# A change to a kernel

A Trainium2 kernel in Tile. Each change is traced through the code before it is run; then its result is given, and at the end why.

## The inputs

From the reference program:

~~~python
D_MODEL = 1024
BATCH = 1
SEQ = 1024
DEPTH = 2
N_MIXERS = 2
N_ATTN_LAYERS = (DEPTH + 1) // 2
N_POOL_LAYERS = DEPTH // 2
N_HEADS = 8
HEAD_DIM = D_MODEL // (2 * N_HEADS)
V_DIM = 2 * HEAD_DIM
QK_WIDTH = 2 * N_HEADS * HEAD_DIM
ROT_DIM = HEAD_DIM // 4
ROPE_THETA = 500000.0
Q_BLOCK = 128
SUBLN_EPS = 1e-5
POOL_WINDOWS = (2, 4, 8, 16)
N_POOL_GROUPS = len(POOL_WINDOWS)
POOL_GROUP_DIM = D_MODEL // N_POOL_GROUPS
N_GROUPS = 4
EXPERTS_PER_GROUP = 8
N_EXPERTS = N_GROUPS * EXPERTS_PER_GROUP
TOP_K = 2
D_EXPERT = D_MODEL // 2
MOE_BLOCK = 128
ROUTER_BIAS_SCALE = 0.01
DEEPNORM_ALPHA = (2 * DEPTH) ** 0.25
DEEPNORM_BETA = (8 * DEPTH) ** -0.25
LN_EPS = 1e-5
CHUNK = 64
EPS = 1e-6
ROPE_THETA_2 = 10000.0
RET_HEADS = 4
RET_HEAD_DIM = 64
RET_WIDTH = RET_HEADS * RET_HEAD_DIM
MLA_HEADS = 8
MLA_NOPE = 64
MLA_ROPE = 32
MLA_V = 64
MLA_WIDTH = MLA_HEADS * MLA_V
MLA_Q_RANK = 256
MLA_KV_RANK = 128
GLA_HEADS = 4
GLA_DK = 32
GLA_DV = 64
GLA_KWIDTH = GLA_HEADS * GLA_DK
def setup_inputs(seed=0):
    out = dict(first_inputs(seed))
    for name, value in second_inputs(seed + 1).items():
        if name != "x":
            out[name + "_2"] = value
    return out
def setup_inputs(seed=0):
    import zlib
    import numpy as np
    out = dict(_drawn_inputs(seed))
    spreads = {}
    factors = {'attn_lk1': 3.566,
     'attn_lq2': 4.2,
     'attn_sub_g': 4.379,
     'pool_scale': 6.112,
     'moe_b_grp_router': 6.973,
     'moe_b_exp_router': 5.045,
     'norm_w_2': 6.9,
     'ada_b_2': 2.87,
     'mla_q_norm_2': 8.0,
     'w_uq_2': 2.723,
     'mla_kv_norm_2': 8.0,
     'gla_b_g2_2': 8.0,
     'gla_norm_2': 8.0,
     'final_norm_2': 2.874}
    for name, (base, spread) in spreads.items():
        noise = np.random.default_rng([zlib.crc32(name.encode()), seed]).standard_normal(out[name].shape)
        drawn = base * np.exp(spread * noise) if base else spread * noise
        out[name] = jnp.asarray(drawn.astype(out[name].dtype))
    for name, factor in factors.items():
        out[name] = (out[name] * factor).astype(out[name].dtype)
    return out
~~~

## The kernel

This version passes the check below. Parts that the changes do not touch are left out, as marked.

~~~python
import math
from contextlib import ExitStack
import numpy as np
import concourse.bass as bass
import concourse.tile as tile
from concourse import mybir
from concourse.bass import ds
F32 = mybir.dt.float32
F32R = mybir.dt.float32r
BF16 = mybir.dt.bfloat16
I32 = mybir.dt.int32
AF = mybir.ActivationFunctionType
# ... lines 13 to 15 left out
S = 1024
D = 1024
P = 128
NT = S // P
KD = D // P
NH = 8
def host_consts():
    c = {}
    f = np.float32
    c["ident"] = np.eye(P, dtype=f)
# ... lines 26 to 53 left out
    same = ch[:, None] == ch[None, :]
    c["gmask"] = np.stack([(i[None, :] >= i[:, None]) & same, (i[None, :] < i[:, None]) & same], 1).astype(f)
    c["qmask"] = np.where(ch[None, :] > ch[:, None], f(-2.0 ** 100), f(0)).astype(f)
    return c
class Ctx:
    def __init__(self, tc, a):
        self.tc, self.nc, self.a = tc, tc.nc, a
        self.n = 0
    def name(self, s):
        self.n += 1
        return f"{s}_{self.n}"
    def split(self, src, hi, lo, lo_eng=None):
        self.nc.scalar.activation(hi, src, AF.Copy)
        (lo_eng or self.nc.vector).tensor_tensor(lo, src, hi.bitcast(F32), op=ALU.subtract)
    def mm3(self, out, wh, wl, xh, xl, start, stop):
        mm = self.nc.tensor.matmul
# ... lines 70 to 88 stand in the diff
        hi, lo = w[:, 0], w[:, 1]
        for j in range(0, a, a // steps):
            k = slice(j, j + a // steps)
            self.split(raw[:, k], hi[:, k], lo[:, k], lo_eng)
        return hi, lo
    def rsqrt(self, pool, v, shape):
# ... lines 95 to 120 stand in the diff
        return w[:, 0], w[:, 1]
def phase_qkv(g, x_in, v_sb, fill):
    tc, nc, a = g.tc, g.nc, g.a
    w_qkv = a["attn_w_qkv"][0]
    qd, kd = a["qd"], a["kd"]
    with tc.tile_pool(name="p1", bufs=1) as p1, tc.tile_pool(name="p1w", bufs=2) as pw, \
         tc.tile_pool(name="p1ps", bufs=2, space=PSUM) as ps:
        xh = p1.tile([P, KD, S], F32R, name="xh")
        xl = p1.tile([P, KD, S], F32R, name="xl")
        piece = lambda c0: g.load_raw(w_qkv[:, c0:c0 + 256].rearrange("(k p) c -> p k c", p=P), pw, "wraw")
        for t in range(NT):
            if t == 2:
# ... lines 133 to 139 stand in the diff
            for wi, dst in ((0, qd), (1, kd)):
                c0 = wi * D + b * 256
                raw, first = piece(c0) if first is None else first, None
                wh = pw.tile([P, 2, KD, P], F32R, tag="whi", name=g.name("whi"))
                wl = pw.tile([P, 2, KD, P], F32R, tag="wlo", name=g.name("wlo"))
                rv = raw.rearrange("p k (hm j d) -> p j k hm d", hm=4, d=8)
                for j in range(4):
                    g.split(rv[:, j], wh[:, 0].rearrange("p k (j hm d) -> p j k hm d", j=4, d=8)[:, j],
                            wl[:, 0].rearrange("p k (j hm d) -> p j k hm d", j=4, d=8)[:, j])
                g.split(raw.rearrange("p k (hm d) -> p k hm d", hm=4)[:, :, :, 32:64],
                        wh[:, 1].rearrange("p k (hm d) -> p k hm d", hm=4), wl[:, 1].rearrange("p k (hm d) -> p k hm d", hm=4))
                fhl = [[pw.tile([P, S], F32R, tag=tag, name=g.name(tag)) for tag in ("fh", "fl")] for m in range(2)]
                for half in range(2):
                    for m, (fh, fl) in enumerate(fhl):
                        acc = ps.tile([P, 512], F32, tag="acc", name=g.name("acc"), bufs=4)
                        sl = slice(half * 512, half * 512 + 512)
                        for k in range(KD):
                            g.mm3(acc, wh[:, m, k], wl[:, m, k], xh[:, k, sl], xl[:, k, sl], k == 0, k == KD - 1)
# ... lines 158 to 167 left out
                        if wi == 0:
                            nc.scalar.activation(fh[:, sl], f, AF.Copy, scale=0.125)
                            nc.vector.scalar_tensor_tensor(fl[:, sl], f, 0.125, fh[:, sl].bitcast(F32), op0=ALU.mult, op1=ALU.subtract)
                        else:
                            g.split(f, fh[:, sl], fl[:, sl])
                for m, (fh, fl) in enumerate(fhl):
                    for part, src in ((0, fh), (1, fl)):
                        d4 = dst[4 * b:4 * b + 4, part]
                        if m == 0:
                            for j in range(4):
                                nc.sync.dma_start(d4[:, j * 8:j * 8 + 8, :], src[j * 32:j * 32 + 32].bitcast(F32))
                        else:
                            nc.sync.dma_start(d4[:, 32:64, :], src.bitcast(F32))
                fill(3 * b + wi, pw, ps)
            c0 = 2 * D + b * 256
            raw = piece(c0)
            wh, wl = (pw.tile([P, KD, 256], F32R, tag=tag, name=g.name(tag)) for tag in ("whi", "wlo"))
            g.split(raw, wh, wl)
            for t in range(NT):
                acc = ps.tile([P, 512], F32, tag="acc", name=g.name("acc"), bufs=4)
                for k in range(KD):
                    g.mm3(acc[:, :256], xh[:, k, t * P:t * P + P], xl[:, k, t * P:t * P + P], wh[:, k], wl[:, k], k == 0, k == KD - 1)
                nc.scalar.activation(v_sb[b][:, t], acc[:, :256], AF.Copy)
            fill(3 * b + 2, pw, ps)
class Attention:
# ... lines 193 to 196 left out
    def lambdas(self, pc):
# ... lines 198 to 202 left out
        for j, nm in enumerate(("attn_lq1", "attn_lk1", "attn_lq2", "attn_lk2")):
# ... lines 204 to 217 left out
        nc.vector.tensor_copy(self.idb, g.ident)
# ... lines 219 to 223 left out
    def load(self, h):
        g, nc, a = self.g, self.g.nc, self.g.a
        qk = self.qk[h] = []
        for m in range(2):
            r = 2 * h + m
            q, kh, kl = (self.pk[h % 2].tile([P, S], F32R, tag=f"{n}{m}", name=g.name(n)) for n in ("q", "kh", "kl"))
            nc.sync.dma_start(q.bitcast(F32), a["qd"][r].rearrange("s d t -> (s d) t"))
            for half in range(2):
                nc.sync.dma_start(kh[64 * half:64 * half + 64].bitcast(F32), a["kd"][r, 0])
                nc.sync.dma_start(kl[64 * half:64 * half + 64].bitcast(F32), a["kd"][r, 1])
            qk.append((q, kh, kl))
    def tile(self):
        return self.PS.tile([P, S], F32, tag="S", name=self.g.name("S"), bufs=3)
    def scores(self, h, i):
# ... lines 238 to 246 left out
        else:
            s_m = [self.tile() for _ in range(2)]
# ... lines 249 to 264 left out
        for m in range(2):
            p = pp.tile([P, 512 if small else S], F32, tag=f"p{m}{sz}", name=g.name("p"), bufs=2 if m else 3)
            nc.scalar.activation(p[:, :n], s_m[m][:, :n], AF.Exp, bias=mx[:, m:m + 1], accum_out=sm[m])
            p_m.append(p)
# ... lines 269 to 275 left out
    def turn(self, p, i):
        g, nc = self.g, self.g.nc
        pT = []
        for j0 in range(0, i + 1, 4):
            n = min(4, i + 1 - j0)
            s = self.half()
            for j in range(n):
                nc.tensor.transpose(s[:, j * P:j * P + P], p[:, (j0 + j) * P:(j0 + j) * P + P], g.ident)
# ... lines 284 to 288 left out
            pT.append(x)
# ... lines 290 to 299 left out
    def norm(self, h):
# ... lines 301 to 314 left out
        G.tensor_tensor(r0, self.s0.pop(h), g.mone, op=ALU.pow)
# ... lines 316 to 321 left out
    def norm_last(self, k):
        g, nc, pp, B = self.g, self.g.nc, self.pp, self.g.nc.vector
        h, two = NH - 1, slice(k, NT - k, NT - 1 - 2 * k)
# ... lines 325 to 334 left out
        tp = self.half().rearrange("p (k d) -> p k d", d=P)
        for j in range(2):
            nc.tensor.transpose(tp[:, j], o[:, j], g.ident)
        nc.scalar.activation(self.oT[:, h].rearrange("p (k d) -> p k d", d=P)[:, two], tp[:, 0:2], AF.Copy, scale=self.sub_g)
    def turn_out(self, h):
        nc, o = self.g.nc, self.oraw.pop(h)
        tp = self.tile()
        for k in range(NT):
            nc.tensor.transpose(tp[:, k * P:k * P + P], o[:, k], self.g.ident)
        nc.scalar.activation(self.oT[:, h], tp, AF.Copy, scale=self.sub_g)
    def run(self, oT, fill):
        g, tc = self.g, self.g.tc
        self.oT = oT
        with tc.tile_pool(name="p2k", bufs=1) as pk, tc.tile_pool(name="p2c", bufs=1) as pc, tc.tile_pool(name="p2p", bufs=2) as self.pp, \
             tc.tile_pool(name="p2ps", bufs=4, space=PSUM) as self.PS:
            self.pk.append(pk)
# ... lines 351 to 354 left out
            for n in range(4 * NH + 2):
                for kind, step, lag in order:
# ... lines 357 to 361 left out
                    if step == 0:
                        if kind == "long" and k == 0:
                            if h + 1 < NH:
                                self.load(h + 1)
# ... lines 366 to 371 left out
                    else:
                        self.out(st.pop((kind, u)), h, i)
# ... lines 374 to 386 left out
def layer_norm(g, pool, z, dst, gb, eps=1e-5):
# ... lines 388 to 397 left out
    for c in range(2):
        sl = slice(c * 512, c * 512 + 512)
# ... lines 400 to 409 left out
    rs = g.rsqrt(pool, v, [P, 1])
    sh = pool.tile([P, 1], F32, tag="ln_sh", name=g.name("sh"))
    nc.vector.scalar_tensor_tensor(sh, mv[:, 0:1], -1.0, rs, op0=ALU.mult, op1=ALU.mult)
    return rs, sh
def norm_apply(g, z, stats, gb):
    nc = g.nc
    rs, sh = stats
    nc.scalar.activation(z, z, AF.Identity, scale=rs, bias=sh)
    nc.vector.tensor_mul(z, z, gb[:, 0])
    nc.gpsimd.tensor_tensor(z, z, gb[:, 1], op=ALU.add)
def load_gb(g, pool, tag, layer, n):
    gb = pool.tile([P, 2, D], F32, tag=tag, name=g.name("gb"))
    for j, a in enumerate((g.a["ln_g"], g.a["ln_b"])):
# ... lines 423 to 428 stand in the diff
        self.wr = pool.tile([P, KD, 36], F32, tag="wr", name=g.name("wr"))
        nc.sync.dma_start(self.wr[:, :, 0:4], a["moe_w_grp_router"][layer].rearrange("(k p) c -> p k c", p=P))
        nc.sync.dma_start(self.wr[:, :, 4:36], a["moe_w_exp_router"][layer].rearrange("(k p) c -> p k c", p=P))
        self.br = pool.tile([P, 36], F32, tag="br", name=g.name("br"))
        nc.sync.dma_start(self.br[:, 0:4], a["moe_b_grp_router"][layer:layer + 1].broadcast_to([P, 4]))
# ... lines 434 to 455 stand in the diff
        hv = self.h[t].rearrange("p (k d) -> p k d", d=P)
        for q in range(2):
            tp = ps.tile([P, 4, P], F32, tag="tp", name=g.name("tp"))
            for k in range(4):
                nc.tensor.transpose(tp[:, k], hv[:, 4 * q + k], g.ident)
            nc.scalar.activation(hT[:, 4 * q:4 * q + 4], tp, AF.Copy)
        nc.scalar.dma_start(self.hd[t * P:(t + 1) * P], self.h[t])
        return hT
    def logits(self, t, hT, ps):
        g, nc = self.g, self.g.nc
        lp = ps.tile([P, 512], F32, tag="tp", name=g.name("lp"))
        for k in range(KD):
            nc.tensor.matmul(lp[:, :36], hT[:, k], self.wr[:, k], start=k == 0, stop=k == KD - 1)
# ... lines 469 to 472 left out
    def temp(self, pool, lead, T, trail, n, dt=F32):
        lead, trail = tuple(lead), tuple(trail)
        x = pool.tile([P, math.prod(lead + (4,) + trail)], dt, tag="t_" + n, name=self.g.name(n))
        shape = lead + (T,) + trail
        names = [f"d{j}" for j in range(len(shape))]
        return x[:, 0:math.prod(shape)].rearrange(f"p ({' '.join(names)}) -> p {' '.join(names)}", **dict(zip(names, shape)))
    def onehot(self, pool, src, n, tab, tag):
        g, nc, T = self.g, self.g.nc, src.shape[1]
        mx = self.temp(pool, (), T, (), tag + "mx")
        nc.vector.tensor_reduce(mx, src, axis=AX.X, op=ALU.max)
        oh = self.temp(pool, (), T, (n,), tag + "oh")
        nc.vector.tensor_tensor(oh, src, mx[:, :, None].broadcast_to([P, T, n]), op=ALU.is_equal)
# ... lines 485 to 489 left out
    def route(self, t0, t1, pool, ps):
        g, nc = self.g, self.g.nc
        T, B = t1 - t0, nc.vector
        ts = slice(t0, t1)
        lg = self.lg[:, ts]
        if t0 == 0:
# ... lines 496 to 500 left out
            self.sg = pool.tile([P, 2, 32], F32, name=g.name("sg"))
            self.sums(ps, "tb", bufs=2)
        t_ = lambda a, b, n, dt=F32: self.temp(pool, a, T, b, n, dt)
        bc = lambda ap, shape: ap.broadcast_to(shape)
# ... lines 505 to 519 left out
        for s in range(1, t1):
            lo = max(s, t0)
            nc.tensor.matmul(pos[:, lo - t0:T], g.ones_bf, self.M[:, lo - s:t1 - s], start=False, stop=s == t1 - 1)
# ... lines 523 to 526 left out
        if t1 == NT:
            self.slots()
# ... lines 529 to 558 left out
    def windows(self, pool, t0, t1):
        g, B, T, ts = self.g, self.g.nc.vector, t1 - t0, slice(t0, t1)
        Bm = self.temp(pool, (2,), T, (3, 32), "Bm")
        for k in range(2):
            shape = [P, T, 2, 32]
            B.tensor_tensor(Bm[:, k, :, 0:2], self.OH[:, k, ts, None, :].broadcast_to(shape),
                            g.tcode[:, k, ts, :, None].broadcast_to(shape), op=ALU.mult)
        A = self.temp(pool, (2,), T, (P,), "A")
        shape = [P, 2, T, P]
        B.tensor_tensor(A, g.iota[:, None, None, :].broadcast_to(shape), self.pos[:, :, ts, None].broadcast_to(shape), op=ALU.is_equal)
# ... lines 569 to 576 left out
        for k in range(2):
            for t in range(t0, t1):
                self.g.nc.tensor.matmul(out, A[:, k, t - t0], Bm[:, k, t - t0], start=k + t == 0, stop=k == 1 and t == NT - 1)
    def slots(self):
        self.g.nc.vector.tensor_scalar(self.idx, self.tb, 2.0 * S, None, op0=ALU.add)
    def slot_gates(self):
        B = self.g.nc.vector
        B.tensor_copy(self.sg[:, 0], self.tg[:, 0])
        B.tensor_scalar(self.sg[:, 1], self.tb[:, 1], -1.0 * S, ALPHA, op0=ALU.is_lt, op1=ALU.mult)
    def gather(self, xg, idx):
        self.g.nc.gpsimd.indirect_dma_start(out=xg, out_offset=None, in_=self.hd,
            in_offset=bass.IndirectOffsetOnAxis(ap=idx, axis=0), bounds_check=S - 1, oob_is_err=False)
    def x_t(self, xg, pool, ps):
# ... lines 590 to 596 stand in the diff
        acc = [ps.tile([P, 512], F32, tag=f"acc{j}", name=g.name("gu")) for j in range(2)]
        for kb in range(2):
            if kb == 1 and between is not None:
                between()
            for j, w in enumerate((wg, wu)):
# ... lines 602 to 608 stand in the diff
        sg = pool.tile([P, 512], F32, tag="sgu", name=g.name("sgu"))
        nc.scalar.activation(sg, acc[0], AF.Silu)
        nc.vector.tensor_mul(sg, sg, acc[1])
        return sg
    def turn_mid(self, sg, pool, ps):
        g, nc = self.g, self.g.nc
# ... lines 615 to 638 stand in the diff
                                          bounds_check=2 * S - 1, oob_is_err=False)
        if no_dep is not None:
            for o in no_dep:
                g.tc.declare_no_dep(st.ins, o.ins, reason="other rows")
            no_dep.append(st)
    def run(self, xgs, ahead):
        g, nc, tc, a, l = self.g, self.g.nc, self.g.tc, self.g.a, self.l
        wg, wu, wd = a["moe_w_gate"][l], a["moe_w_up"][l], a["moe_w_down"][l]
        near = dict(reuse_waits="tile")
        with tc.tile_pool(name=g.name("moe"), bufs=2, **near) as pool, tc.tile_pool(name=g.name("moeps"), bufs=2, space=PSUM, **near) as ps:
            for x in xgs:
                nc.gpsimd.memset(x, 0.0)
            no_dep = []
            buf = lambda e: xgs[e % 4]
            down = lambda e, mid: self.down(None, mid, buf(e), self.sg[:, :, e:e + 1], self.idx[:, 1, e:e + 1], pool, ps, no_dep)
            gather = lambda e: self.gather(buf(e), self.idx[:, 0, e:e + 1])
            for e in range(3):
# ... lines 656 to 667 stand in the diff
                    gather(e + 3)
                sg = nsg
            down(31, self.turn_mid(sg, pool, ps))
        spare = ahead()
        with tc.tile_pool(name=g.name("more"), bufs=1, **near) as pool, tc.tile_pool(name=g.name("moreps"), bufs=1, space=PSUM, **near) as ps:
            self.wp = OnePiece(g, *spare)
            nr = nc.values_load(self.nround[0:1, 0:1], min_val=0, max_val=7, skip_runtime_bounds_check_because="a count of comparisons")
            with tc.For_i(0, nr, 1):
                xg = pool.tile([P, D], F32, tag="xg", name=g.name("xg"))
                nc.gpsimd.memset(xg, 0.0)
                nc.vector.tensor_scalar(self.pos, self.pos, -float(P), None, op0=ALU.add)
                self.sums(ps, "tb", bufs=2)
                for t0 in (0, 4):
                    self.gates(self.windows(self.rt, t0, t0 + 4), t0, t0 + 4)
                self.slots()
                self.slot_gates()
                with tc.For_i(0, 32, 1) as e:
# ... lines 685 to 687 left out
                    nc.vector.tensor_copy(gc, self.sg[:, :, ds(e, 1)])
                    self.gather(xg, ic[:, 0])
                    x = self.x_t(xg, pool, ps)
                    one = lambda w: w[ds(e, 1)].rearrange("o r c -> (o r) c")
                    sg = self.gate_up(one(wg), one(wu), x, pool, ps)
                    self.down(one(wd), self.turn_mid(sg, pool, ps), xg, gc, ic[:, 1], pool, ps, None)
# ... lines 694 to 698 left out
def consts(g, pool, tmp):
    nc, a = g.nc, g.a
    g.ident = pool.tile([P, P], F32, name="ident")
    nc.sync.dma_start(g.ident, a["ident"])
# ... lines 703 to 720 left out
def proj_piece(w, j):
    n, kb = divmod(j, 2)
    return w[kb * 512:kb * 512 + 512, n * 512:n * 512 + 512].rearrange("(k p) c -> p k c", p=P)
def proj_ln(g, W, act, order, late, h, gb, moe, released, fill=None, first=None):
# ... lines 725 to 727 left out
    with tc.tile_pool(name=g.name("pl"), **near) as pool, tc.tile_pool(name=g.name("plps"), space=PSUM, **near) as ps:
        def cut(t):
            if t == 0 and first is not None:
                ah, al = first[:, 0], first[:, 1]
            else:
                ah, al = (pool.tile([P, KD, P], F32R, tag=tag, name=g.name(tag)) for tag in ("ah", "al"))
            n = KD // len(act)
            for ks in firsts if t == 0 else (order,):
                for j in range(len(act)):
                    k = [x for x in ks if x // n == j]
                    if k:
                        k0, k1 = min(k), max(k) + 1
                        with tc.high_priority(100) if t == 0 and first is not None else ExitStack():
                            g.split(act[j][:, k0 - j * n:k1 - j * n, t * P:t * P + P], ah[:, k0:k1], al[:, k0:k1])
            return ah, al
        def mm(acc, a, n, ks):
            for k in ks:
                wh, wl = W[2 * n + k // 4]
                g.mm3(acc, a[0][:, k], a[1][:, k], wh[:, k % 4], wl[:, k % 4], k == order[0], k == order[-1])
        a = cut(0)
        for t in range(NT):
            z = h[t]
            acc = [ps.tile([P, 512], F32, tag=f"acc{n}", name=g.name("acc"), bufs=1) for n in range(2)]
            nxt = cut(t + 1) if t + 1 < NT else None
# ... lines 752 to 767 left out
            a = nxt
            if fill is not None:
                fill(t, pool)
        moe.logits(NT - 1, moe.turn(NT - 1, ps, pool), ps)
def t_gemm(g, wh, wl, col, xh, xl, acc, nk=KD):
    for k in range(nk):
        g.mm3(acc, wh[:, k, col:col + P], wl[:, k, col:col + P], xh[:, k], xl[:, k], k == 0, k == nk - 1)
class Pooling:
    order = (3, 2, 1, 0)
    def __init__(self, g, wp, H, R):
        self.g, self.wp, self.H, self.R = g, wp, H, R
    def load(self, gi, tag):
        a = self.g.a
        return self.g.load_raw(a["pool_w_grp"][0].rearrange("g (c p) d -> p (g c) d", p=P) if gi is None else
                            a["pool_w_in"][0][:, gi * 256:gi * 256 + 256].rearrange("(k p) c -> p k c", p=P), self.R, tag)
    def start(self):
        self.ws = [self.wp.split(self.load(gi, tag)) for gi, tag in zip(self.order, ("r4", "r5"))]
# ... lines 785 to 788 left out
        acc = ps.tile([P, 512], F32, tag="acc", name=g.name("acc"))
# ... lines 790 to 805 left out
    def group(self, gi, ps):
        g, nc = self.g, self.g.nc
        ph, pl = (self.R.tile([P, 2, S], F32R, tag=tag, name=g.name("ph")) for tag in ("r6", "r7"))
        for m in range(2):
            g.split(self.chunk(gi, m), ph[:, m], pl[:, m])
        gh, gl = (x[:, 2 * gi:2 * gi + 2] for x in self.wg)
        for m in range(2):
            for half in range(2):
                acc = ps.tile([P, 512], F32, tag="acc", name=g.name("acc"))
                sl = slice(half * 512, half * 512 + 512)
                t_gemm(g, gh, gl, m * P, ph[:, :, sl], pl[:, :, sl], acc, 2)
                nc.scalar.activation(self.chunk(gi, m)[:, sl], acc, AF.Copy, scale=self.ls[:, 2 * gi + m:2 * gi + m + 1])
    def run(self, x, pool, ps, last_load, after):
        g, nc, a = self.g, self.g.nc, self.g.a
        with g.tc.issue_after(last_load):
            raws = [self.load(self.order[2], "r7"), self.load(None, "r5")]
        self.mavg = pool.tile([P, 4, 16], F32, name="mavg")
        nc.sync.dma_start(self.mavg, a["mavg"])
        self.ls = pool.tile([P, KD], F32, name="ls")
        nc.sync.dma_start(self.ls, a["pool_scale"].rearrange("o (k p) -> p (o k)", p=P))
        self.y = [self.H.tile([P, 4, S], F32, tag="wcut", name=g.name("yT")) for _ in range(2)]
        jm = [(j, m) for j in range(2) for m in range(2)]
        acc = [ps.tile([P, 512], F32, tag="acc", name=g.name("acc")) for _ in jm]
        for part in range(2):
            sl = slice(part * 256, part * 256 + 256)
            for (j, m), c in zip(jm, acc):
                t_gemm(g, *self.ws[j], m * P, *(y[:, :, sl] for y in x[0]), c[:, sl])
        for (j, m), c in zip(jm, acc):
# ... lines 834 to 837 left out
        w, self.wg = (self.wp.split(raw) for raw in raws)
        raw = self.load(self.order[3], "r4")
        for j in (2, 3):
# ... lines 841 to 844 left out
            if j == 2:
                w = self.wp.split(raw)
# ... lines 847 to 851 left out
def mod_rows(g, layer, blk, pool, buf, state):
    nc, a = g.nc, g.a
    if "c" not in state:
        c = pool.tile([P, KD], F32, tag="c", name="c_raw", bufs=1)
        nc.sync.dma_start(c, a["c_2"].rearrange("o (k p) -> p (o k)", p=P))
        ce = pool.tile([P, KD], F32, tag="ce", name="c_exp", bufs=1)
        nc.scalar.activation(ce, c, AF.Exp, scale=-1.0)
# ... lines 859 to 865 left out
    sl = slice(blk * 512, blk * 512 + 512)
    s = pool.tile([P, 512], F32, tag="adas", name=g.name("adas"))
    for kb in range(4):
        w = buf().rearrange("p (k c) -> p k c", k=2)
        nc.sync.dma_start(w, a["ada_w_2"][layer, kb * 256:kb * 256 + 256, sl].rearrange("(k p) c -> p k c", p=P))
        for k in range(2):
            ck = c[:, 2 * kb + k:2 * kb + k + 1]
            if kb + k == 0:
# ... lines 874 to 877 left out
def mod_store(g, md, pool, ps, state):
# ... lines 879 to 881 left out
    layer, sl, s = state.pop("sum")
    acc = ps.tile([P, 512], F32, tag="tp", name=g.name("mod"))
# ... lines 884 to 888 left out
def rope_tables(g, pool, rd, part):
# ... lines 890 to 894 left out
    sl = slice(part * n, part * n + n)
# ... lines 896 to 899 left out
    for j in range(2):
# ... lines 901 to 910 left out
        nc.scalar.activation(cs[:, 0], an, AF.Sin, scale=0.5)
# ... lines 912 to 916 left out
class Second:
# ... lines 918 to 922 left out
    def h(self, shape, dtype=F32):
        return self.H.tile(shape, dtype, tag="wcut", name=self.g.name("h"))
    def r(self, j, shape, dtype=F32):
        return self.R.tile(shape, dtype, tag=f"r{j}", name=self.g.name("r"))
    def load_mod(self, l, pool, tag, tmp, ttag):
        g, nc = self.g, self.g.nc
        self.mod = pool.tile([P, 2, D], F32, tag=tag, name=g.name("mod"))
        nw = tmp.tile([P, D], F32, tag=ttag, name=g.name("nw"))
        nc.sync.dma_start(self.mod[:, 0], self.md[l:l + 1, D:2 * D].broadcast_to([P, D]))
        nc.sync.dma_start(self.mod[:, 1], self.md[l:l + 1, 0:D].broadcast_to([P, D]))
        nc.sync.dma_start(nw, g.a["norm_w_2"][l:l + 1].broadcast_to([P, D]))
        nc.vector.scalar_tensor_tensor(self.mod[:, 0], self.mod[:, 0], 1.0, nw, op0=ALU.add, op1=ALU.mult)
    def start_layer(self):
        self.x2 = [[self.h([P, KD, 512], F32R) for part in range(2)] for half in range(2)]
# ... lines 937 to 949 left out
    def turn_input(self, t, hn, tp=None):
        g, nc = self.g, self.g.nc
        if tp is None:
            tp = self.PS.tile([P, S], F32, tag="tp", name=g.name("tp"))
        tp = tp.rearrange("p (k t) -> p k t", t=P)
# ... lines 955 to 957 left out
    def piece(self, c0, raw=None):
        g, nc = self.g, self.g.nc
        if raw is None:
            raw = self.raw_pool.tile([P, KD, P], F32, tag="wraw", name=g.name("wraw"))
# ... lines 962 to 965 left out
        hi, lo = (self.W.tile([P, KD, P], F32R, tag=tag, name=g.name(tag)) for tag in ("whi", "wlo"))
# ... lines 967 to 973 left out
    def tcol(self, tag="A"):
        wh, wl = self.next_piece()
        acc = self.ps(tag)
# ... lines 977 to 981 left out
    def natural(self, dst):
# ... lines 983 to 985 left out
        tp = self.ps("B").rearrange("p (t c) -> p t c", c=P)
# ... lines 987 to 989 left out
    def first_tiles(self, feed):
        accs = [self.ps("A") for _ in self.first]
# ... lines 992 to 998 left out
    def rope64(self, acc, dst):
# ... lines 1000 to 1002 left out
        for q in range(4):
            src = slice(32 * (q ^ 1), 32 * (q ^ 1) + 32)
# ... lines 1005 to 1016 left out
    def store_mix(self, v, z, chunk, eng=None):
        g, nc = self.g, self.g.nc
        (eng or nc.vector).tensor_tensor(z, v, z, op=ALU.mult)
        hi, lo = self.t4("tb"), self.t4("lo")
# ... lines 1021 to 1099 left out
        nc.scalar.activation(ab, ab, AF.Exp, scale=-1.0)
# ... lines 1101 to 1110 left out
        nc.scalar.activation(en, cum, AF.Exp, scale=-1.0)
# ... lines 1112 to 1170 left out
    def mixers(self, feed):
        g, nc, a, l = self.g, self.g.nc, self.g.a, self.l
        with ExitStack() as es:
# ... lines 1174 to 1177 left out
            accs = self.first_tiles(feed)
# ... lines 1179 to 1273 left out
    def mla(self, late, early):
        g, nc, a, l = self.g, self.g.nc, self.g.a, self.l
        B = nc.vector
        scale = 96.0 ** -0.5
# ... lines 1278 to 1286 left out
        for k in range(2):
            raw = self.uq[:, k]
# ... lines 1289 to 1303 left out
        def rotary(grp):
            f, u, hi = t4("tb"), t4("z"), t4("p")
# ... lines 1306 to 1325 left out
        def heads(pair):
# ... lines 1327 to 1336 left out
            for q in range(2):
                h = 2 * pair + q
                src = acc[64 * q:64 * q + 64]
# ... lines 1340 to 1400 left out
        for n in range(len(todo) + 4):
# ... lines 1402 to 1411 left out
            if n in (42, 52, 58):
                raws = self.load_out((n - 42) // 8, [early.tile([P, 2, 512], F32, tag=f"wq{j}", name=g.name("wo")) for j in range(2)])
                if n < 58:
                    self.split_out(n // 50, raws, nc.gpsimd)
        self.split_out(2, raws, None)
        self.split_out(3, self.load_out(3, [t4("p").rearrange("p (k c) -> p k c", k=2) for _ in range(2)]), None)
    def attend_scores(self, qs, ks, i, sm, pool, late):
# ... lines 1419 to 1422 left out
        q = slice(i * P, i * P + P)
# ... lines 1424 to 1433 left out
        p = late.tile([P, 512], F32, tag="ps", name=g.name("ps"), bufs=2) if small else self.t4("p")
        nc.scalar.activation(p[:, :n], s[:, :n], AF.Exp, bias=mx, accum_out=sm)
        return p
    def attend_sums(self, pair, sums, pool):
        g, nc = self.g, self.g.nc
        nc.vector.reciprocal(sums, sums)
        tp = self.PSs.tile([P, 512], F32, tag="S", name=g.name("rt"))
        nc.tensor.transpose(tp[0:16, 0:P], sums.rearrange("p h t -> p (h t)"), g.ident)
        r = pool.tile([16, P], F32, tag="rt", name=g.name("rt"))
        nc.scalar.activation(r, tp[0:16, 0:P], AF.Copy)
        nc.sync.dma_start(self.rrd[pair].rearrange("h (t c) -> (h t) c", c=P), r)
        rb = self.t4("lo")
# ... lines 1446 to 1448 left out
    def attend_turn(self, p, i, pT):
        g, nc = self.g, self.g.nc
        for j0 in range(0, i + 1, 4):
            j1 = min(j0 + 4, i + 1)
            tp = self.PSt.tile([P, 4, P], F32, tag="T", name=g.name("T"))
            for j in range(j0, j1):
                nc.tensor.transpose(tp[:, j - j0], p[:, j * P:j * P + P], g.ident)
            if i < 4:
                nc.scalar.activation(pT[:, j0:j1], tp[:, 0:j1 - j0], AF.Copy)
            else:
                g.split(tp[:, 0:j1 - j0], pT[:, j0:j1, 0], pT[:, j0:j1, 1])
    def attend_short(self, pT, i, h, vf, u):
# ... lines 1461 to 1465 left out
        r = slice(64 * (h % 2), 64 * (h % 2) + 64)
        nc.scalar.activation(u[0:64, i * P:i * P + P], o[r, 0:P], AF.Copy)
    def attend_out(self, pT, i, h, vv, u):
# ... lines 1469 to 1472 left out
        sl = slice(i * P, i * P + P)
        nc.scalar.activation(u[:, sl], o[:, 0:P], AF.Copy)
        nc.vector.tensor_add(u[:, sl], o[:, P:2 * P], u[:, sl])
    def load_out(self, piece, raws):
        nc, a, l = self.g.nc, self.g.a, self.l
        n, kb = divmod(piece, 2)
        for q in range(2):
            r0 = kb * 512 + q * 256
            nc.sync.dma_start(raws[q], a["w_out_2"][l][r0:r0 + 256, n * 512:n * 512 + 512].rearrange("(k p) c -> p k c", p=P))
        return raws
    def split_out(self, piece, raws, lo_eng):
        if piece == 0:
            self.wo = []
        hi, lo = (self.r(s, [P, 4, 512], F32R) for s in ((6, 7), (0, 3), (4, 5), (1, 2))[piece])
        for q in range(2):
            self.g.split(raws[q], hi[:, 2 * q:2 * q + 2], lo[:, 2 * q:2 * q + 2], lo_eng)
        self.wo.append((hi, lo))
    def load_mix(self, t, pool):
        g, nc = self.g, self.g.nc
        m = pool.tile([P, 2, KD, P], F32R, tag="mx", name=g.name("mx"))
# ... lines 1493 to 1496 left out
    def products(self, acc, m, n, ks):
        for k in ks:
            wh, wl = self.wo[2 * n + k // 4]
            self.g.mm3(acc[:, n * 512:n * 512 + 512], m[:, 0, k], m[:, 1, k], wh[:, k % 4], wl[:, k % 4], k == 0, k == 5)
# ... lines 1501 to 1508 left out
    def first_pieces(self, raws):
        self.first = [self.piece(c0, raw) for c0, raw in zip(self.todo, raws)]
    def layer(self, feed, xres, finish):
# ... lines 1512 to 1517 left out
        if finish is None:
            self.l += 1
            self.weights()
        else:
            self.wes.enter_context(self.pool("ofill", 1, side="right")).tile([P, 4, D], F32, name=g.name("fill"))
        with self.pool("ox", 2) as pool, self.pool("om", 2, side="right") as pm, self.pool("oc", 1) as pc, self.pool("owr", 2) as self.raw_pool, self.pool("oxps", 2, space=PSUM) as self.PS:
            hn = [pool.tile([P, D], F32, tag="hn", name=g.name("hn"))]
            x = pool.tile([P, D], F32, tag="x", name=g.name("x"))
            ms = [self.load_mix(t, pm) for t in range(2)]
            accs = [self.PS.tile([P, S], F32, tag="acc", name=g.name("acc")) for t in range(2)]
            for n in range(2):
                for t in range(2):
                    self.products(accs[t], ms[t], n, (0, 1, 2, 3, 4, 6, 7))
            for t in range(2):
                for n in range(2):
                    self.products(accs[t], ms[t], n, (5,))
            gt = pc.tile([P, D], F32, tag="gt", name=g.name("gt"))
            for t in range(NT):
                if t > 0:
                    hn.append(pool.tile([P, D], F32, tag="hn", name=g.name("hn")))
                    x = pool.tile([P, D], F32, tag="x", name=g.name("x"))
                if t > 1:
                    ms.append(self.load_mix(t, pm))
                    accs.append(self.PS.tile([P, S], F32, tag="acc", name=g.name("acc")))
                    for n in range(2):
                        self.products(accs[t], ms[t], n, (0, 1, 2, 3, 4, 6, 7, 5))
                nc.sync.dma_start(x, xres[t * P:t * P + P])
                if t == 0:
                    nc.sync.dma_start(gt, self.md[l:l + 1, 2 * D:3 * D].broadcast_to([P, D]))
                    if finish is None:
                        self.load_mod(l + 1, pc, "mod", pool, "hn")
                        self.start_layer()
                self.output(t, x, accs[t], gt, hn[t])
                if finish is not None:
# ... lines 1552 to 1560 left out
def b2_consts(g, pool, tmp):
    nc, a = g.nc, g.a
    def load(name, shape):
        t = pool.tile(shape, F32, name="c_" + name)
        nc.sync.dma_start(t, a[name])
        return t
    g.r_dm = load("r_dm", [P, 4, P])
    g.r_kw = load("r_kw", [P, 4])
    g.r_qw = load("r_qw", [P, 2, P])
    g.r_sd = load("r_sd", [P, 2])
    g.bones = load("bones", [P, P])
    g.tri16 = load("tri16", [P, P])
    g.gmask = load("gmask", [P, 2, P])
# ... lines 1574 to 1583 left out
    nc.vector.tensor_copy(g.idb, g.ident)
# ... lines 1585 to 1590 left out
def program(tc, a, out):
    nc = tc.nc
    g = Ctx(tc, a)
    dram = lambda name, shape: nc.dram_tensor(name, shape, F32).ap()
    a["qd"], a["kd"] = dram("qd", (16, 2, 64, S)), dram("kd", (16, 2, 64, S))
    hd, h2d, yd = dram("hd", (S, D)), dram("h2d", (S, D)), dram("yd", (2 * S, D))
    hd1, yd1 = dram("hd1", (S, D)), dram("yd1", (2 * S, D))
    md, zd, mixd, rd = dram("md", (2, 3 * D)), dram("zd", (512, S)), dram("mixd", (2, D, S)), dram("rd", (2, 2, P, S))
    qrd, rrd = dram("qrd", (2, 2, P, S)), dram("rrd", (4, 2, S))
    x1d, x2d = dram("x1d", (S, D)), dram("x2d", (S, D))
# ... lines 1601 to 1603 left out
    rows = lambda ap, t: ap[t * P:t * P + P]
    with pool_of("const") as cp, ExitStack() as r2:
        with pool_of("tmp") as tmp:
            consts(g, cp, tmp)
        near = lambda name, bufs, **kw: tc.tile_pool(name=g.name(name), bufs=bufs, reuse_waits="tile", **kw)
        right, st = ExitStack(), ExitStack()
        with pool_of("pk0") as pk, pool_of("v") as vp:
# ... lines 1611 to 1614 left out
            def fill(j, pool, ps):
# ... lines 1616 to 1620 left out
                elif j == 11:
                    at.load(0)
# ... lines 1623 to 1625 left out
            ep, raws = ex.enter_context(near("ex", 4, side="right")), []
            at.run(oT, lambda h: raws.append(g.load_raw(proj_piece(a["attn_w_o"][0], h - 4), ep, "w")) if h >= 4 else None)
        H, R = r2.enter_context(near("H", 4)), r2.enter_context(near("R", 1))
        cut, slots = (H, "wcut"), [(R, f"r{j}") for j in (4, 5, 6)]
        spare = lambda: (R.tile([P, 2048], F32, tag="r3", name=g.name("wraw")), H.tile([P, 2, 2048], F32R, tag="wcut", name=g.name("wcut")))
        moe_slots = lambda wx: slots + [(wx, "w")] * 3 + [(R, f"r{j}") for j in (2, 7, 3)]
        W = [g.split_w(raw, *cut, steps=n) for raw, n in zip(raws, (4, 2, 1, 1))]
        ex.close()
        first = R.tile([P, 2, KD, P], F32R, tag="r0", name=g.name("first"))
        pairs = lambda j=0: [R.tile([P, 2, D], F32, tag=f"r{j}", name=g.name("h")) for j in (j, 1, 2, 3)]
        single = lambda hs: [x[:, j] for x in hs for j in range(2)]
        xg_bufs = lambda: single([R.tile([P, 2, D], F32, tag=f"r{j}", name=g.name("xg")) for j in range(2)])
# ... lines 1638 to 1641 left out
        wp = Weights(g, slots, cut)
        with near("rt", 1) as rt:
            moe = Moe(g, 0, wp, rt, h, hd, yd)
            gb = load_gb(g, R, "r7", 0, 0)
            moe.prefetch(3)
            def released():
                right.close()
                wp.use(moe_slots(right.enter_context(near("wx", 3, side="right"))), 3)
                moe.prefetch(3)
            proj_ln(g, W, [oT], tuple(range(8)), 1, h, gb, moe, released, lambda t, pool: rope_tables(g, pool, rd, t) if t < 4 else None, first)
            pooling = Pooling(g, wp, H, R)
            def ahead():
                right.close()
                pooling.start()
                gbs.append(load_gb(g, R, "r6", 0, 1))
                return spare()
            gbs = []
            moe.run(xg_bufs(), ahead)
        wp.use(slots[:2])
        with near("pm", 2) as pool, near("pmps", 4, space=PSUM) as ps:
            with near("hT", 1, side="right") as tp:
                x2 = [[tp.tile([P, KD, 512], F32R, name=f"pool_{half}{part}") for part in range(2)] for half in range(2)]
                with near("cb0ps", 2, space=PSUM) as tps:
                    h = single(pairs())
                    for t in range(NT):
                        if t % 2 == 0:
                            y = H.tile([P, 2, 2, D], F32, tag="wcut", name=g.name("y"))
# ... lines 1669 to 1675 stand in the diff
                pooling.run(x2, pool, ps, moe.yload.ins, lambda: out_piece(*cut))
            w1 = ExitStack()
            wx = w1.enter_context(near("wo", 2, side="right"))
            out_piece(wx, "w")
            out_piece(wx, "w")
            out_piece(*cut)
        wp.use(slots)
        with near("rt1", 1) as rt:
            moe1 = Moe(g, 1, wp, rt, h, hd1, yd1)
            gb = load_gb(g, R, "r7", 1, 0)
            moe1.prefetch(3)
            order = tuple(2 * gi + m for gi in pooling.order for m in range(2))
            proj_ln(g, W, pooling.y, order, 2, h, gb, moe1, lambda: None)
            w1.close()
            wp.use(moe_slots(right.enter_context(near("wx1", 3, side="right"))), 3)
            gbs, L = [], Second(g, H, R, md, zd, mixd, rd, qrd, rrd, x2d)
            def ahead():
                right.close()
                w0 = R.tile([P, 2, KD, P], F32, tag="r0", name=g.name("w0"))
# ... lines 1695 to 1699 left out
                gbs.append(load_gb(g, R, "r6", 1, 1))
# ... lines 1701 to 1703 left out
        with ExitStack() as cb:
# ... lines 1705 to 1707 left out
            def feed(q):
                for n in range(2 * q + 3 if q else 0, 2 * q + 5):
                    if n < NT:
                        y = R.tile([P, 2, D], F32, tag=f"r{(0, 1, 2, 3, 7)[n % 5]}", name=g.name("y"))
                        xs.append(y[:, 0])
                        stats.append(moe1.combine(n, y, xs[n], pool))
                    if 0 <= n - 1 < NT:
                        norm_apply(g, xs[n - 1], stats[n - 1], gbs[0])
                        nc.sync.dma_start(rows(x1d, n - 1), xs[n - 1])
                    if 0 <= n - 2 < NT:
                        hn.append(L.take_input(n - 2, xs[n - 2], pool))
# ... lines 1719 to 1723 left out
        def finish(t, x, y, pool):
            if t == 0:
                L.fn = pool.tile([P, D], F32, tag="fn", name="fn", bufs=1)
                nc.sync.dma_start(L.fn, a["final_norm_2"][None, :].broadcast_to([P, D]))
            rs = L.rms(x, y, pool)
            nc.vector.scalar_tensor_tensor(y, x, rs, L.fn, op0=ALU.mult, op1=ALU.mult)
            nc.sync.dma_start(rows(out, t), y)
        L.layer(L.feed, x2d, finish)
        L.wes.close()
def kernel(**inputs):
# ... lines 1734 to 1741 left out
    for name, v in arrays.items():
        key = name[5:] if name.startswith("in_k_") else name[3:]
        args[key] = nc.dram_tensor(name, v.shape, mybir.dt.from_np(v.dtype), kind="ExternalInput").ap()
    out = nc.dram_tensor("out_0_dram", (1, S, D), F32, kind="ExternalOutput").ap()
# ... lines 1746 to 1749 left out
~~~

## The check

Each version is built for the chip and then run in the instruction-level simulator with its race detector on. The run must end, and the outputs must be finite and agree with the reference within bounds. A version can fail by a data race, a semaphore race, a deadlock, NaN or inf, wrong values, a read of memory that it has not written, or a refusal by the build. The simulator fills memory that was never written with NaN and refuses most reads of bytes that still belong to an earlier tile. Tile gives a tile its slot at its first write; tiles of one tag take their slots in the order in which the code first writes them, while other ready work may be reordered; a deadlock over slots is found when the kernel is built.

## Change 1, to the kernel above

~~~diff
--- before.py
+++ after.py
@@ -70,19 +70,19 @@
         mm(out, wh, xh, start=start, stop=False)
         mm(out, wh, xl, start=False, stop=False)
         mm(out, wl, xh, start=False, stop=stop)
-    def transpose_split(self, src, hi, lo, ps, scale=None):
+    def transpose_split(self, src, hi, lo, ps):
         nc = self.nc
         for g in range(2):
             tp = ps.tile([P, 4, P], F32, tag="tp", name=self.name("tp"))
             for k in range(4):
-                nc.tensor.transpose(tp[:, k], src[:, 4 * g + k], self.ident)
+                nc.tensor.transpose(tp[:, k], src[4 * g + k], self.ident)
             self.split(tp, hi[:, 4 * g:4 * g + 4], lo[:, 4 * g:4 * g + 4])
-    def load_raw(self, view, pool, tag):
-        raw = pool.tile([P, 2048], F32, tag=tag, name=self.name("wraw"))
-        a, b = view.shape[1:]
-        raw = raw.rearrange("p (a b) -> p a b", b=b)
-        self.nc.sync.dma_start(raw, view)
-        return raw
+    def load_raw(self, view, pool, tag, b=None):
+        return self.load_into(pool.tile([P, 2048], F32, tag=tag, name=self.name("wraw")), view, b)
+    def load_into(self, raw, view, b=None):
+        by = lambda n: raw.rearrange("p (a b) -> p a b", b=n)
+        self.nc.sync.dma_start(by(view.shape[2]), view)
+        return by(b or view.shape[2])
     def split_w(self, raw, pool, tag, lo_eng=None, steps=1):
         a, b = raw.shape[1:]
         w = pool.tile([P, 2, a, b], F32R, tag=tag, name=self.name("wcut"))
@@ -95,26 +95,29 @@
         y = pool.tile(shape, F32, tag="rs_y", name=self.name("rs_y"))
         self.nc.gpsimd.tensor_tensor(y, v, self.mhalf[:, 0:shape[1]], op=ALU.pow)
         return y
+def even_blocks(x):
+    return [x[:, k] for k in range(KD)]
+def pair_blocks(x):
+    v = x.rearrange("p (a q j) -> p a j q", q=P, j=2)
+    return [v[:, k // 2, k % 2] for k in range(x.shape[1] // P)]
 class Weights:
     def __init__(self, g, slots, cut):
         self.g, self.cut = g, cut
         self.use(slots)
     def use(self, slots, turn=0):
         self.slots, self.turn = slots, turn
-    def load(self, view, slot=None):
+    def load(self, view, slot=None, b=None):
         if slot is None:
             slot = self.slots[self.turn % len(self.slots)]
             self.turn += 1
-        return self.g.load_raw(view, *slot)
+        return self.g.load_raw(view, *slot, b)
     def split(self, raw, lo_eng=None):
         return self.g.split_w(raw, *self.cut, lo_eng)
 class OnePiece:
     def __init__(self, g, raw, cut):
         self.g, self.raw, self.cut = g, raw, cut
-    def load(self, view):
-        raw = self.raw.rearrange("p (a b) -> p a b", b=view.shape[2])
-        self.g.nc.sync.dma_start(raw, view)
-        return raw
+    def load(self, view, slot=None, b=None):
+        return self.g.load_into(self.raw, view, b)
     def split(self, raw):
         w = self.cut.rearrange("p s (a b) -> p s a b", b=raw.shape[2])
         self.g.split(raw, w[:, 0], w[:, 1])
@@ -133,7 +136,7 @@
                 first = piece(0)
             xn = pw.tile([P, KD, P], F32, tag=("fh", "fl")[t % 2], name=g.name("xn"))
             nc.sync.dma_start(xn, x_in[t * P:(t + 1) * P, :].rearrange("p (k d) -> p k d", d=P))
-            g.transpose_split(xn, xh[:, :, t * P:(t + 1) * P], xl[:, :, t * P:(t + 1) * P], ps)
+            g.transpose_split(even_blocks(xn), xh[:, :, t * P:(t + 1) * P], xl[:, :, t * P:(t + 1) * P], ps)
         rope = p1.tile([64, 2, S], F32, name="rope")
         nc.sync.dma_start(rope, a["rope1"])
         for b in range(4):
@@ -423,6 +426,12 @@
         g.nc.sync.dma_start(gb[:, j], a[layer, n:n + 1].broadcast_to([P, D]))
     return gb
 class Moe:
+    @staticmethod
+    def rows(w, kb):
+        return w[kb * 512:kb * 512 + 512].rearrange("(a p j) c -> p a (j c)", p=P, j=2), 512
+    @staticmethod
+    def down_rows(w, kb):
+        return w[kb * 256:kb * 256 + 256].rearrange("(a p j) c -> p a (j c)", p=P, j=2), D
     def __init__(self, g, layer, wp, pool, h, hd, yd):
         self.g, self.l, self.wp, self.rt, self.h, self.hd, self.yd = g, layer, wp, pool, h, hd, yd
         a, nc = g.a, g.nc
@@ -434,22 +443,24 @@
         nc.sync.dma_start(self.br[:, 4:36], a["moe_b_exp_router"][layer:layer + 1].broadcast_to([P, 32]))
         self.lg = pool.tile([P, NT, 36], F32, tag="lg", name=g.name("lg"))
         wg, wu, wd = (a[n][layer] for n in ("moe_w_gate", "moe_w_up", "moe_w_down"))
-        rows = lambda w, kb: w[kb * 512:kb * 512 + 512].rearrange("(k p) c -> p k c", p=P)
-        cols = lambda w, n: w[:, n * 512:n * 512 + 512].rearrange("(k p) c -> p k c", p=P)
         self.views, self.raws = [], []
         for e in range(33):
             if e < 32:
-                self.views += [rows(w[e], kb) for kb in range(2) for w in (wg, wu)]
+                self.views += [self.rows(w[e], kb) for kb in range(2) for w in (wg, wu)]
             if e > 0:
-                self.views += [cols(wd[e - 1], n) for n in range(2)]
+                self.views += [self.down_rows(wd[e - 1], kb) for kb in range(2)]
     def prefetch(self, n):
         for _ in range(n):
             left = len(self.views)
-            self.raws.append(self.wp.load(self.views.pop(0), self.wp.slots[(6 if left > 3 else 9) - left] if left < 7 else None))
+            view, b = self.views.pop(0)
+            self.raws.append(self.wp.load(view, self.wp.slots[(6 if left > 3 else 9) - left] if left < 7 else None, b))
     def next_w(self, lo_eng=None):
         if not self.raws:
             self.prefetch(1)
         return self.wp.split(self.raws.pop(0), lo_eng)
+    def one_w(self, piece):
+        view, b = piece
+        return self.wp.split(self.wp.load(view, b=b))
     def turn(self, t, ps, pool):
         g, nc = self.g, self.g.nc
         hT = pool.tile([P, KD, P], F32, tag="hT", name=g.name("hT"), bufs=1)
@@ -590,7 +601,7 @@
         g = self.g
         xh = pool.tile([P, KD, P], F32R, tag="xgh", name=g.name("xgh"))
         xl = pool.tile([P, KD, P], F32R, tag="xgl", name=g.name("xgl"))
-        g.transpose_split(xg.rearrange("p (k d) -> p k d", d=P), xh, xl, ps)
+        g.transpose_split(pair_blocks(xg), xh, xl, ps)
         return xh, xl
     def gate_up(self, wg, wu, x, pool, ps, lo_eng=None, between=None):
         g, nc = self.g, self.g.nc
@@ -602,7 +613,7 @@
                 if w is None:
                     wh, wl = self.next_w(lo_eng)
                 else:
-                    wh, wl = self.wp.split(self.wp.load(w[kb * 512:kb * 512 + 512].rearrange("(k p) c -> p k c", p=P)))
+                    wh, wl = self.one_w(self.rows(w, kb))
                 for k in range(4):
                     kk = 4 * kb + k
                     g.mm3(acc[j], x[0][:, kk], x[1][:, kk], wh[:, k], wl[:, k], kk == 0, kk == KD - 1)
@@ -615,24 +626,23 @@
         hh = pool.tile([P, 4, P], F32R, tag="hh", name=g.name("hh"))
         hl = pool.tile([P, 4, P], F32R, tag="hl", name=g.name("hl"))
         tp = ps.tile([P, 4, P], F32, tag="tp", name=g.name("tp"))
-        sv = sg.rearrange("p (k d) -> p k d", d=P)
-        for k in range(4):
-            nc.tensor.transpose(tp[:, k], sv[:, k], g.ident)
+        for k, b in enumerate(pair_blocks(sg)):
+            nc.tensor.transpose(tp[:, k], b, g.ident)
         g.split(tp, hh, hl)
         return hh, hl
     def down(self, wd, mid, xg, gate, yidx, pool, ps, no_dep):
         g, nc = self.g, self.g.nc
         hh, hl = mid
         y = pool.tile([P, D], F32, tag="yo", name=g.name("yo"))
-        for n in range(2):
-            if wd is None:
-                wh, wl = self.next_w()
-            else:
-                wh, wl = self.wp.split(self.wp.load(wd[:, n * 512:n * 512 + 512].rearrange("(k p) c -> p k c", p=P)))
-            acc = ps.tile([P, 512], F32, tag="accy", name=g.name("accy"))
-            for k in range(4):
-                g.mm3(acc, hh[:, k], hl[:, k], wh[:, k], wl[:, k], k == 0, k == 3)
-            sl = slice(n * 512, n * 512 + 512)
+        cols = [slice(n * 512, n * 512 + 512) for n in range(2)]
+        accs = [ps.tile([P, 512], F32, tag="accy", name=g.name("accy")) for _ in cols]
+        for kb in range(2):
+            wh, wl = self.next_w() if wd is None else self.one_w(self.down_rows(wd, kb))
+            for acc, sl in zip(accs, cols):
+                for j in range(2):
+                    k = 2 * kb + j
+                    g.mm3(acc, hh[:, k], hl[:, k], wh[:, j, sl], wl[:, j, sl], k == 0, k == 3)
+        for acc, sl in zip(accs, cols):
             nc.scalar.activation(y[:, sl], acc, AF.Copy, scale=gate[:, 0])
             nc.vector.scalar_tensor_tensor(y[:, sl], xg[:, sl], gate[:, 1], y[:, sl], op0=ALU.mult, op1=ALU.add)
         st = nc.gpsimd.indirect_dma_start(out=self.yd, out_offset=bass.IndirectOffsetOnAxis(ap=yidx, axis=0), in_=y, in_offset=None,
@@ -656,12 +666,14 @@
                 gather(e)
             nxt = self.x_t(buf(0), pool, ps)
             for e in range(32):
-                x = nxt
-                if e + 1 < 32:
-                    nxt = self.x_t(buf(e + 1), pool, ps)
-                mid = []
-                between = lambda: mid.append(self.turn_mid(sg, pool, ps))
-                nsg = self.gate_up(None, None, x, pool, ps, None if e else nc.gpsimd, between if e else None)
+                x, mid = nxt, []
+                def between():
+                    nonlocal nxt
+                    if e > 0:
+                        mid.append(self.turn_mid(sg, pool, ps))
+                    if e + 1 < 32:
+                        nxt = self.x_t(buf(e + 1), pool, ps)
+                nsg = self.gate_up(None, None, x, pool, ps, None if e else nc.gpsimd, between)
                 if e > 0:
                     down(e - 1, mid[0])
                 if e + 3 < 32:
@@ -1669,7 +1681,7 @@
                         z = h[t]
                         norm_apply(g, z, moe.combine(t, y[:, t % 2], z, pool), gbs[0])
                         sl = slice(t % 4 * P, t % 4 * P + P)
-                        g.transpose_split(z.rearrange("p (k d) -> p k d", d=P), *(x[:, :, sl] for x in x2[t // 4]), tps)
+                        g.transpose_split(even_blocks(z.rearrange("p (k d) -> p k d", d=P)), *(x[:, :, sl] for x in x2[t // 4]), tps)
                 W = []
                 def out_piece(pool, tag):
                     W.append(g.split_w(wp.load(proj_piece(a["pool_w_out"][0], len(W))), pool, tag))
~~~

### Trace

**Step 1, the hunks in order.**
- `transpose_split` loses `scale` and indexes `src[4 * g + k]`, so it takes a list of blocks. `load_raw` becomes `load_into` with a second view width `b`.
- `even_blocks` and `pair_blocks` are new. `Weights.load` and `OnePiece.load` take `slot` and `b`.
- `phase_qkv` passes `even_blocks(xn)`.
- `Moe.rows` and `Moe.down_rows` are new. The down views are cut by rows (kb) instead of columns (n). `prefetch` unpacks pairs, and `one_w` is new.
- `x_t` and `turn_mid` take column pairs. `gate_up` uses `one_w`.
- `down` allocates two `accy` tiles together and loops kb outside, column halves inside.
- `Moe.run` moves the next `x_t` into `between`.
- `program` passes `even_blocks` of z.

**Step 2, do the contraction indices still match?** In `rows`, `"(a p j) c -> p a (j c)"` with p=128, j=2 on 512 rows gives a=2. The view is [128, 2, 1024], and partition p, block k=2a+j holds row kb*512 + a*256 + 2p + j. With b=512 the raw is reread as [128, 4, 512] at offset a*1024 + j*512 + c, which is block k. `pair_blocks(xg)` block kk takes column (kk//2)*256 + 2q + kk%2. For kb=1, k=3: kk=7, column 768 + 2q + 1; the weight row is 512 + 256 + 2p + 1. They are equal. At kk=0 both give 2p.

**Step 3, the down side.** `down_rows` takes 256 rows: a=1, view [128, 1, 2048], reread with b=D as [128, 2, 1024]. Block j of piece kb is row kb*256 + 2p + j. `turn_mid` block k=2a+j takes sg column a*256 + 2q + j, and `k = 2 * kb + j` picks the same one. `wh[:, j, sl]` is [128, 512], one bank of output. Start is at k=0 and stop at k=3 for each accumulator, and each has its own bank. The sums are unchanged mathematically.

**Step 4, load shapes and names.** `by(view.shape[2])` covers all 2048 elements for 4x512, 2x1024, 1x2048 and the 8x256 views. `split_w` makes [P, 2, 2, 1024] for the down piece, 32768 bytes per partition, as with [P, 2, 4, 512]. `self.g.load_raw(view, *slot, b)` puts b in fourth place, as declared. `OnePiece.split` rearranges the cut with b=1024, giving a=2. `one_w` passes only `view, b=b`, which both load methods accept. Names and sizes close.

**Step 5, operands.** The transposes now read SBUF with a free step of two fp32 elements, with partitions still from dim 0. The PSUM output stays contiguous, so only speed could be touched. `even_blocks` returns x[:, 0..7], the former blocks.

**Step 6, the moved `x_t`.** `nxt` is bound in `run` before the loop, so `nonlocal` has a target. At e=0, `between` skips `turn_mid` and turns buf(1). At e=15, `turn_mid` reads the sg set by `sg = nsg` at e=14, then buf(16%4=0) is turned. At e=31 there is no next. Does gather overtake it? `gather(e + 3)` writes buf((e+3)%4), that is buf(e-1), after `down(e-1)`, and buf(e+1) was gathered at iteration e-2 or in the prologue. `xgh` has two slots: x_e and x_{e+1}. x_{e+1} is first written between the halves of e, when x_{e-1} has no remaining reader. This closes.

**Step 7, prefetch count.** There are 32*4 + 32*2 = 192 views, in the order gate/up of e followed by down of e-1. The consumers pop in that order, and the `left` arithmetic sees the same lengths.

**Step 8, PSUM in the main loop.** `moeps` has `bufs=2`: acc0, acc1, tp and accy at two banks each come to eight. Two accy tiles live at once fit the two slots. The next expert's pair waits for the evacuation of the earlier pair, and that evacuation does not depend on the new pair.

**Step 9, PSUM in the second loop.** `down` is also called in the For_i body: `self.down(one(wd), self.turn_mid(sg, pool, ps), xg, gc, ic[:, 1], pool, ps, None)`. Its ps is `tc.tile_pool(name=g.name("moreps"), bufs=1, space=PSUM, **near)`. The allocation `ps.tile([P, 512], F32, tag="accy", name=g.name("accy"))` has no bufs of its own, so the tag has one slot. Do the two tiles need to live together?

The trace at kb=0: accs[0] gets k=0 and k=1 and takes the slot at its first write. Then accs[1] wants its first write at k=0. The slot is freed only when all accessors of accs[0] are done: its k=2 and k=3 matmuls in kb=1, and the `nc.scalar.activation(y[:, sl], acc, ...)` after the kb loop. All of those come later in the code.

**Step 10, could reordering save it?** Suppose the k=2, 3 matmuls of accs[0] are moved ahead of accs[1]'s first write. They need the kb=1 weights. Here wp is `OnePiece(g, *spare)`, whose split writes `self.cut`, one fixed tile. The kb=1 split must follow every reader of the kb=0 contents, among them accs[1]'s k=0 and k=1 matmuls with `wh[:, j, sl]`. The cycle is accs[1] k=0, then slot release by accs[0], then accs[0] k=2, then the kb=1 split, then accs[1] k=0 and 1. No order satisfies it.

In the earlier text one accy tile was allocated, filled and evacuated per n, so one slot was enough.

**Step 11, does it depend on nr?** The loop count is a runtime value, but the body is traced and scheduled at build whatever nr is. The slot cycle is therefore met while building.

**Step 12, `x_t` and `turn_mid` in that pool.** Their tp tiles are used one after another. `gate_up` has acc0 and acc1 under separate tags. No further trouble shows there.

**Step 13, weighing.** The layout algebra, load shapes, closure and main loop all close. The single-slot `accy` in `moreps`, with two accumulators open across kb, is a certain circular wait on every schedule. The forecast is a deadlock over slots found by the build, before any value is computed.

Verdict before the run: it deadlocks (chance of passing: 3 in 100).

### Result

The version deadlocked.

~~~text
DeadlockException: Deadlock detected!
Tile accy_2138_11455 (needed by I-11465, InstMatmult from kernel.py::70) is waiting for a slot of tag 'accy' of pool 'moreps_2116' (bufs=1); all of that tag's slots are held by accy_2137_11454.
If the tiles on a line above must be live at the same time, raise bufs= for their tag or give some of them another tag.
  line 1758, in kernel: with tile.TileContext(nc) as tc:
~~~

## Trying a fix

Steps 9 and 10 found it: `accy_2138_11455`, the second of `accs`, waits for the single slot of `accy` in `moreps_2116` (bufs=1), which `accy_2137_11454` holds until its later products and evacuation. The tag needs two slots in `moreps`, so `down` should ask for them itself.

~~~diff
--- before.py
+++ after.py
@@ -636,5 +636,5 @@
         y = pool.tile([P, D], F32, tag="yo", name=g.name("yo"))
         cols = [slice(n * 512, n * 512 + 512) for n in range(2)]
-        accs = [ps.tile([P, 512], F32, tag="accy", name=g.name("accy")) for _ in cols]
+        accs = [ps.tile([P, 512], F32, tag="accy", name=g.name("accy"), bufs=2) for _ in cols]
         for kb in range(2):
             wh, wl = self.next_w() if wd is None else self.one_w(self.down_rows(wd, kb))
~~~

With two slots both accumulators can stay open over the kb loop, and the fixed cut is rewritten only after all four first-half products groups have read it. `moeps` keeps its eight banks. `moreps` needs five for acc0, acc1, tp and accy, and likely two for `tb`, so seven of eight. The remaining risks are a further PSUM tag in left-out lines and a later fault that the build never reached. Chance of passing: 91 in 100.

The patched version passed the check.

The pass confirms that the pools `moeps` and `moreps` fit and that the outputs agree in the simulator; the patched version was not run on a chip. It cures the fault for the check and keeps the row pairing, the kb loop and the moved `x_t`. It gives up one more PSUM bank in `moreps`. The two banks for `tb` rest on the printed call `self.sums(ps, "tb", bufs=2)`; the body of `sums` is left out, so the total of seven is not shown by the printed lines.

## Why change 1 failed

Tiles of one tag share that tag's `bufs` slots and take them at first write; the rule comes from the stated check. A slot comes back only after the last use of the tile in it, so accumulators that must be live at the same time need a slot each, in every pool of the helper where that holds.

In the earlier kernel one `accy` tile was filled and evacuated per n, before the next was written, so the single slot sufficed.

On a chip. The build stops while the instructions are being ordered, so no program exists and nothing reaches a chip.

The trace in hindsight. The forecast was right, with the right cause. Step 9 decided it, step 10 closed the escape by reordering, and step 11 placed the failure in the build.

Step 4 gives "32768 bytes per partition", but 2 x 2 x 1024 x 4 is 16384, as is 2 x 4 x 512 x 4. The equality it argued for holds.

The patched version keeps the row pairing, the moved `x_t` and the main loop's two slots, and the check showed no second fault in it.

To carry over. When a loop interchange makes several accumulators of one tag live at once, check the tag's slot count in every pool passed to that helper, including a `bufs=1` pool of a rarely run loop body. Check too whether single-buffered weights bar the order that would free the slot.
